# A change to a kernel

A Trainium2 kernel in raw Bass. Each change is traced through the code before it is run; then its result is given, and at the end why.

## The inputs

From the reference program:

~~~python
D_MODEL = 2048
BATCH = 1
SEQ = 256
DEPTH = 1
HEAD_DIM = 128
GRID_W = 64
Q_BLOCK = 128
A_Q_HEADS = 8
A_KV_HEADS = 2
A_GROUP = A_Q_HEADS // A_KV_HEADS
B_HEADS = 8
WIN_ROWS_MAX = 8
WIN_COLS = 16
A_WIDTH = A_Q_HEADS * HEAD_DIM
B_WIDTH = B_HEADS * HEAD_DIM
MIX_WIDTH = A_WIDTH + B_WIDTH
A_KV_WIDTH = A_KV_HEADS * HEAD_DIM
IN_WIDTH = A_WIDTH + 2 * A_KV_WIDTH + 3 * B_WIDTH
D_FF = 4 * D_MODEL
PLE_DIM = 256
ROPE_THETA = 10000.0
ROPE_AXIS_DIM = HEAD_DIM // 2
NORM_EPS = 1e-6
CTX_LEN = 256
D_CONV = D_MODEL // 2
CONV_WIDTH = 31
CONV_PAD = (CONV_WIDTH - 1) // 2
D_HGRN = D_MODEL // 2
HGRN_HEAD_DIM = 128
HGRN_HEADS = D_HGRN // HGRN_HEAD_DIM
HGRN_CHUNK = 64
D_FF_2 = 4 * D_MODEL
N_MOD = 6
EPS = 1e-6
D_IN = 5 * D_HGRN + 2 * D_CONV + 2 * D_MODEL
_drawn_inputs = setup_inputs
def setup_inputs(seed=0):
    out = dict(first_inputs(seed))
    for name, value in second_inputs(seed + 1).items():
        if name != "x":
            out[name + "_2"] = value
    return out
def setup_inputs(seed=0):
    import zlib
    import numpy as np
    out = dict(_drawn_inputs(seed))
    spreads = {}
    factors = {'q_norm': 3.73,
     'k_norm': 3.203,
     'pre_ple_norm': 5.635,
     'ctx_2': 8.0,
     'c_ctx_2': 8.0,
     'b_mod_2': 3.637,
     'norm_pre_mix_2': 5.952,
     'norm_post_mix_2': 7.9,
     'norm_pre_mlp_2': 6.643,
     'norm_post_mlp_2': 7.849,
     'conv_dw_b_2': 64.0,
     'conv_ln_g_2': 64.0,
     'conv_ln_b_2': 200.0,
     'hgrn_lb_logits_2': 8.0,
     'hgrn_norm_g_2': 8.0}
    for name, (base, spread) in spreads.items():
        noise = np.random.default_rng([zlib.crc32(name.encode()), seed]).standard_normal(out[name].shape)
        drawn = base * np.exp(spread * noise) if base else spread * noise
        out[name] = __import__('jax').numpy.asarray(drawn.astype(out[name].dtype))
    for name, factor in factors.items():
        out[name] = (out[name] * factor).astype(out[name].dtype)
    return out
~~~

## The kernel

This version passes the check below. Parts that the changes do not touch are left out, as marked.

~~~python
from contextlib import ExitStack
import numpy as np
import concourse.bass as bass
from concourse import mybir
ALU = mybir.AluOpType
ACT = mybir.ActivationFunctionType
F32 = mybir.dt.float32
F32R = mybir.dt.float32r
I8 = mybir.dt.int8
AX_X = mybir.AxisListType.X
P = 128
T = 256
TH = T // P
# ... lines 14 to 17 left out
GRID = 64
ROWS = T // GRID
# ... lines 20 to 23 left out
RPB_R, RPB_C = 15, 31
WIN = 16
EPS = 1e-6
SCALE = float(HD) ** -0.5
# ... lines 28 to 43 left out
_n = 0
for _g in VEC_GROUPS:
    for _name, _rows in _g:
        COL[_name] = _n
# ... lines 48 to 54 stand in the diff
NORMS = ["norm0", "norm1", "norm2"] + MODS
POSTS = ["post0", "post1", "post2", "post3", "post4"]
ROOTS = ["norm0", "post0", "norm1", "normc", "post1", "norm2", "post2", "norm3", "post3", "norm4", "post4"]
RMS = {k: n for n, k in enumerate(ROOTS)}
WHOLE = {k: n for n, k in enumerate(("norm0", "norm1", "normc", "post1", "norm2"))}
def shape_constants():
    t = np.arange(T)
    n = HD // 4
    freq = (np.float32(10000.0) ** (-np.arange(n, dtype=np.float32) / np.float32(n))).astype(np.float32)
    ar = (t // GRID).astype(np.float32)[:, None] * freq[None]
    ac = (t % GRID).astype(np.float32)[:, None] * freq[None]
    cos = np.concatenate([np.cos(ar), np.cos(ar), np.cos(ac), np.cos(ac)], 1)
    sin = np.concatenate([-np.sin(ar), np.sin(ar), -np.sin(ac), np.sin(ac)], 1)
    rope = np.stack([cos, sin]).astype(np.float32)
    rope = rope.reshape(2, TH, P, HD).transpose(2, 0, 1, 3).reshape(P, -1)
    c = np.arange(P) % GRID
    c0 = np.clip(c - WIN // 2, 0, GRID - WIN)
    kc = np.arange(GRID)
    inside = (kc[None] >= c0[:, None]) & (kc[None] < c0[:, None] + WIN)
    colmask = np.where(inside, 0.0, FAR).astype(np.float32)
    ident = np.eye(P, dtype=np.float32)
    small = np.concatenate([ident, np.ones((P, P), np.float32)], 1)
    j = np.arange(P)[:, None]
    q = np.arange(P)[None]
    split = []
    for m in LEVELS:
        first = np.array([b + i for b in range(0, P, 2 * m) for i in range(m)])
        mid = q // (2 * m) * (2 * m) + m
# ... lines 83 to 97 stand in the diff
        masks.append((s // (2 * m) == tt // (2 * m)) & ((s % (2 * m) < m) != (tt % (2 * m) < m)))
    masks.append(s == tt)
    sums = np.concatenate([x.astype(np.float32) for x in sums], 1)
    masks = np.concatenate([x.astype(np.float32) for x in masks], 1)
    early = np.concatenate([rope, colmask], 1)
    return {"k_small": small, "k_early": np.ascontiguousarray(early),
            "k_sums": np.ascontiguousarray(sums), "k_masks": np.ascontiguousarray(masks)}
def build(nc, I, out):
    ctx = ExitStack()
    with ctx:
        base = nc.sbuf_base + (-nc.sbuf_base) % 64
        limit = nc.sbuf_usable_end
        cursor = [base]
        def at(name, shape, dt, offset):
            size = int(np.prod(shape[1:])) * (1 if dt == I8 else 4)
            assert offset + size <= limit, (name, offset + size, limit)
            return nc.alloc_sbuf_tensor_at(name, shape, dt, offset=offset)
        def sb(name, shape, dt):
            size = int(np.prod(shape[1:])) * (1 if dt == I8 else 4)
            t = at(name, shape, dt, cursor[0])
            cursor[0] += size + (-size) % 32
# ... lines 119 to 121 left out
        K = 1024
        raw = sb("raw", [P, NSLOT, 2, NCH], F32)
        whi_at = cursor[0]
        whi = sb("whi", [P, NSLOT, 2, NCH], F32R)
        wlo_at = cursor[0]
        wlo = sb("wlo", [P, NSLOT, 2, NCH], F32R)
        xhi_at = cursor[0]
        xhi = sb("xhi", [P, KT, T], F32R)
        xlo_at = cursor[0]
        xlo = sb("xlo", [P, KT, T], F32R)
        hhi_at = cursor[0]
        hhi = sb("hhi", [P, KT, T], F32R)
        hlo_at = cursor[0]
        hlo = sb("hlo", [P, KT, T], F32R)
        res_at = cursor[0]
# ... lines 137 to 139 left out
        ones = small[:, P:2 * P]
        cols = sb("cols", [P, NCOL], F32)
        mcol = sb("mcol", [P, 5, KT], F32)
        modT = sb("modT", [P, NMOD * KT, 2], F32)
# ... lines 144 to 149 stand in the diff
        stat = sb("stat", [P, 160], F32)
        ngain_at = cursor[0]
        ngain = sb("ngain", [P, NCH], F32)
        work_at = cursor[0]
# ... lines 154 to 156 left out
        xs = at("xs", [P, TH, D], F32, work_at + 16 * K)
        yrow = at("yrow", [P, TH, D], F32, work_at)
        gbc = at("gbc", [P, D], F32, work_at + 32 * K)
        rrow = at("rrow", [P, TH, NCH], F32, work_at + 32 * K)
        sqrow = at("sqrow", [P, TH, NCH], F32, work_at + 36 * K)
        erow = at("erow", [P, TH, D], F32, work_at + 16 * K)
        trow = at("trow", [P, TH, D], F32, work_at + 16 * K)
        tjunk = at("tjunk", [P, D], F32, work_at + 32 * K)
# ... lines 165 to 167 left out
        gbc4 = at("gbc4", [P, D], F32, work_at + 16 * K)
        ojunk = at("ojunk", [P, TH, NCH], F32, work_at + 24 * K)
        sig = at("sig", [P, TH, NCH], F32, tcol_at)
        rjunk = at("rjunk", [P, TH, NCH], F32, work_at + 44 * K)
        crow = at("crow", [P, TH, D], F32, xhi_at)
        hrow = at("hrow", [P, TH, D], F32, xlo_at)
        prow = at("prow", [P, TH, PLE], F32, work_at + 56 * K)
        vecs = at("vecs", [P, len(VEC_GROUPS), P], F32, work_at + 52 * K)
        xjunk = [at("xjunk0", [P, D], F32, work_at + 4 * K), at("xjunk1", [P, D], F32, work_at + 22 * K)]
        MSLOT = 4
        mraw = at("mraw", [P, MSLOT, 2, NCH], F32, work_at + 40 * K)
# ... lines 179 to 182 left out
        bm = at("bm", [P, TH, B_H, T], F32, work_at + 36 * K)
        NB = B_H * RPB_R * RPB_C
        bias_rows = nc.dram_tensor("bias_rows", (GRID, NB), F32, kind="Internal").ap()
        qkT = at("qkT", [P, 26, T], F32, hhi_at)
        prob = at("prob", [P, 2, TH, T], F32, hhi_at + 26 * K)
        probT = [at("probT0", [P, TH, T], F32, hhi_at + 30 * K), at("probT1", [P, TH, T], F32, work_at + 52 * K)]
        gqk = at("gqk", [P, NA * HD], F32, hhi_at)
        rota = at("rota", [P, 2, SET * HD], F32, hhi_at + 8 * K)
        cv = at("cv", [P, TH, DH], F32, work_at + 32 * K)
        cf = at("cf", [P, 2, TH, DH], F32, work_at)
        lfc = [at("lfc0", [P, TH, DH], F32, work_at + 40 * K), at("lfc1", [P, TH, DH], F32, work_at + 16 * K)]
        S0 = at("S0", [P, 2, DH], F32, work_at + 40 * K)
        lb = at("lb", [P, 2, DH], F32, work_at + 48 * K)
        lt = at("lt", [P, 2, DH], F32, work_at + 40 * K)
        le = at("le", [P, 2, DH], F32, hhi_at + 8 * K)
        mask_rows = at("mask_rows", [P, len(LEVELS) + 1, P], F32, xhi_at)
# ... lines 199 to 202 left out
        cgrow = at("cgrow", [P, 2, TH, NCH], F32, res_at + 8 * K)
        uT = at("uT", [P, HH, T], F32, work_at + 48 * K)
        yT = at("yT", [P, HH, T], F32, res_at + 8 * K)
        ysq = at("ysq", [P, HH, T], F32, res_at)
        uhi = at("uhi", [P, HH, T], F32R, res_at)
        ulo = at("ulo", [P, HH, T], F32R, res_at + 8 * K)
        lnm = at("lnm", [P, T], F32, work_at + 56 * K)
        GW = NCH
        LF = [at("lf0", [P, 2, TH, GW], F32, work_at + 48 * K), at("lf1", [P, 2, TH, GW], F32, hhi_at)]
        LFR = [at("lf0r", [P, 2, TH, GW], F32R, work_at + 48 * K), at("lf1r", [P, 2, TH, GW], F32R, hhi_at)]
        qT = [at("qT0", [P, 2, T], F32, work_at + 56 * K), at("qT1", [P, 2, T], F32, hhi_at + 8 * K)]
        kT = [at("kT0", [P, 2, 2, T], F32, tcol_at), at("kT1", [P, 2, 2, T], F32, hhi_at + 10 * K)]
        qinit = at("qinit", [P, 2, 2, P], F32, hhi_at + 14 * K)
        qfar = at("qfar", [P, 2, 2, P], F32, ngain_at)
        sc = at("sc", [P, 2, 2, TH, P], F32, hlo_at)
# ... lines 218 to 224 stand in the diff
            a, b = max(0, -dd), max(0, dd)
            off = dd if of_input else 0
            if ct < HH // 2:
                return x.rearrange("p (r c) -> p r c", c=GRID)[:, :, a + off:GRID - b + off]
            return x[:, (a + off) * GRID:T + (off - b) * GRID]
# ... lines 230 to 243 stand in the diff
        TB = [4, 5]
        MB = 6
        landed = [sem(f"landed{i}") for i in range(NSLOT)]
        hi_done = sem("hi_done")
        lo_done = sem("lo_done")
        pe_done = sem("pe_done")
# ... lines 250 to 320 left out
        kt_done = sem("kt_done")
# ... lines 322 to 324 left out
        d_done = sem("d_done")
        qk_done = sem("qk_done")
# ... lines 327 to 362 left out
        S = {}
# ... lines 364 to 384 left out
        plan = {}
# ... lines 386 to 400 left out
        stage("pw", 4, 4)
# ... lines 402 to 410 left out
        for name, kinds, c0, per in MOD_PLAN:
            where = [8 * (c0 + j) + u for j, count in enumerate(per) for u in AT[count]]
            assert len(where) == 8 * len(kinds)
            for m, kind in enumerate(kinds):
                both = kind == "b"
                n = n_both if both else n_one
                n_both, n_one = n_both + both, n_one + (not both)
                for r in range(8):
                    a = where[8 * m + r]
                    MOD_AT.setdefault((name, a // 8), {})[a % 8] = len(MODQ)
                    MODQ.append((n, r, n_sum, 2 if both else 1, n_ops))
# ... lines 422 to 433 left out
        def merge(*extras):
            out = {}
            for e in extras:
                for u, f in e.items():
                    out.setdefault(u, []).append(f)
# ... lines 439 to 449 left out
        def slots(table, first, n=8):
            return {s - first: f for s, f in table.items() if first <= s < first + n}
# ... lines 452 to 465 left out
        def _(sp):
# ... lines 467 to 469 left out
            def vector_loads():
                for gi, group in enumerate(VEC_GROUPS):
                    r = 0
                    for name, rows in group if gi else ():
                        if name == "conv_dw_w_2a":
                            src = I["conv_dw_w_2"][0].rearrange("a (b p) -> (a b) p", p=P)[0:128]
                        elif name == "conv_dw_w_2b":
                            src = I["conv_dw_w_2"][0].rearrange("a (b p) -> (a b) p", p=P)[128:248]
                        elif name == "c_ctx_2":
                            src = I[name].rearrange("(b p) -> b p", p=P)
                        else:
                            src = I[name][0].rearrange("(b p) -> b p", p=P)
                        sp.dma_start(vecs[r:r + rows, gi, :], src).then_inc(vec_in, 16)
                        r += rows
            def bias_rows_out():
                sp.dma_start(bias_rows, bass.AP(I["rel_pos_bias"].tensor, 0, [[0, GRID], [1, NB]])).then_inc(bias_copied, 16)
            def head_gains():
                sp.dma_start(gqk[:, 0:A_Q * HD].rearrange("p (h d) -> p h d", d=HD),
                             bass.AP(I["q_norm"].tensor, 0, [[0, P], [0, A_Q], [1, HD]])).then_inc(gqk_in, 16)
                sp.dma_start(gqk[:, A_Q * HD:].rearrange("p (h d) -> p h d", d=HD),
                             bass.AP(I["k_norm"].tensor, 0, [[0, P], [0, A_KV], [1, HD]])).then_inc(gqk_in, 16)
            def tables():
                sp.dma_start(early[:], I["k_early"]).then_inc(early_in, 16)
            def load(src, p, s):
                if not (isinstance(p, int) and p < NSLOT):
                    sp.wait_ge(lo_done, p - (NSLOT - 1))
                sp.dma_start(raw[:, s % NSLOT], src).then_inc(landed[s % NSLOT], 16)
            def chunk(w, p, col, n=8, s=0, extra=()):
                for u in range(n):
                    load(w[:, u, :, bass.ds(col, NCH)], p + u, s + u)
                    if u in extra:
                        extra[u]()
            def bias_load(n):
                r, h = n // B_H, n % B_H
                src = bass.AP(bias_rows.tensor, h * RPB_R * RPB_C + (7 - r) * RPB_C + 15,
                              [[NB - 1, GRID], [RPB_C, ROWS], [1, GRID]])
                dst = bm[GRID * (r % 2):GRID * (r % 2) + GRID, r // 2, h].rearrange("p (a b) -> p a b", a=ROWS)
                sp.dma_start(dst, src).then_inc(bias_in, 16)
# ... lines 508 to 568 left out
        def _(act):
            def split(p, s):
                if isinstance(p, int) and p >= n_pieces:
                    return
                act.wait_ge(landed[s % NSLOT], (p - s % NSLOT) * 4 + 16)
                if not (isinstance(p, int) and p < NSLOT):
                    act.wait_ge(pe_done, p - (NSLOT - 1))
                nc.scalar.activation(whi[:, s % NSLOT], raw[:, s % NSLOT], ACT.Copy).then_inc(hi_done, 1)
            def chunk(p, evac=None, n=8, s=0, extra=(), held=0):
                for u in range(n):
                    if u in extra:
                        extra[u]()
                    if u < n - held:
                        split(p + (3 + u), s + 3 + u)
                if evac:
                    act.wait_ge(pe_done, p + n)
                    evac()
# ... lines 586 to 612 left out
            def c_exps():
                act.wait_ge(vec_cols, 2)
                nc.scalar.activation(stat[:, 64:96], cols[:, COL["c_2"]:COL["c_2"] + 32], ACT.Exp, scale=-1.0).then_inc(c_exp, 1)
# ... lines 616 to 635 left out
            act.wait_ge(pe_done, plan["o"][0])
# ... lines 637 to 642 left out
            def softmax_exp(i):
                act.wait_ge(mx_done, i + 1)
                for th in range(TH):
                    if i < B_H:
                        src, sc = prob[:, i % 2, th], 1.0
                    else:
                        src, sc = ps[:, i % 2, th * T:(th + 1) * T], SCALE
# ... lines 650 to 704 left out
            def mlp(k, u0, scale, extras):
                p0, g0 = plan[k]
                t0 = TG[k][0]
                for i in range(NSB):
                    for j, (kind, c) in enumerate(SEQ):
# ... lines 710 to 724 left out
                        evac = relu if kind == "U" else evac_to(yrow, c * NCH, g) if i == 0 else None
# ... lines 726 to 740 left out
            def mod_high(k, g, dst):
                act.wait_ge(t_free, TG[k][0] + g + 1)
                nc.scalar.activation(dst[:, 2 * g:2 * g + 2], tcol[:, g % 2], ACT.Copy).then_inc(t_hi, 1)
# ... lines 744 to 750 left out
            def lower_bound_in():
                act.wait_ge(m_mul, n_mlp1_ops)
                for n, t in enumerate((lb, lt)):
                    act.dma_start(t[:], bass.AP(I["hgrn_lb_logits_2"].tensor, n * DH, [[0, P], [2 * DH, 2], [1, DH]])).then_inc(lg_in, 16)
            def embedding_in():
# ... lines 756 to 758 left out
                act.dma_start(sums[:].rearrange("p a b -> p (a b)"), I["k_sums"]).then_inc(sums_in, 16)
            def post1_gain():
                act.wait_ge(pe_done, plan["ctx"][0])
# ... lines 762 to 767 left out
            def lb_exps():
                act.wait_ge(lb_diff, 3)
                nc.scalar.activation(le[:], lb[:], ACT.Exp)
                nc.scalar.activation(lt[:], lt[:], ACT.Exp).then_inc(lb_exp, 1)
# ... lines 772 to 774 left out
            def lb_softmax():
                act.wait_ge(lb_log, 1)
                nc.scalar.activation(lb[:], lb[:], ACT.Exp).then_inc(lb_soft, 1)
# ... lines 778 to 784 left out
            def ctx_decay(n):
                act.wait_ge(cs_done, n + 1)
                nc.scalar.activation(lfc[n // 2][:, :, n % 2 * NCH:(n % 2 + 1) * NCH], ps[:, TB[0]:TB[0] + 2], ACT.Exp).then_inc(cs_exp, 1)
# ... lines 788 to 800 left out
            for c in range(5):
                evac = evac_to(cv, c * NCH, ctx_group(c)) if c < 2 else \
                    evac_to(cf[:, (c - 2) // 2], c % 2 * NCH, ctx_group(c), ACT.Exp, -1.0)
                chunk(p0 + 8 * c, evac, extra=slots(ctx_slots, 8 * c))
# ... lines 805 to 837 left out
            for c in range(4):
                chunk(p0 + 8 * c, lambda c=c: gate_out(c, g0 + c), extra=slots(gate_slots, 8 * c))
            chunk(plan["ctxb"][0], evac_to(cf[:, 1], NCH, ctx_group(5), ACT.Exp, -1.0),
                  extra={1: lambda: post2_squares(3), 3: lambda: norm3_squares(0), 4: lambda: norm3_squares(1), 5: lambda: norm3_squares(2),
                         6: lambda: norm3_squares(3), 7: norm3_scale})
            def mask_rows_in():
                act.wait_ge(pe_done, plan["x2"][0])
# ... lines 845 to 849 left out
            def sig_only(dst, col, g):
                def f():
                    for th in range(TH):
                        ins = nc.scalar.activation(dst[:, th, col:col + NCH], ps[:, bank(g) + th], ACT.Sigmoid)
                    ins.then_inc(sig_done, 1)
                return f
            def half_evac(dst, c, g, func=ACT.Copy):
                def f():
                    for th in range(TH):
                        ins = nc.scalar.activation(dst[:, c % 2, th], ps[:, bank(g) + th], func)
# ... lines 860 to 865 left out
            def cast_sums():
                act.wait_ge(cs_done, 4)
                nc.scalar.activation(sums_r[:], sums[:], ACT.Copy).then_inc(sums_cast, 1)
# ... lines 869 to 876 left out
            def forget_out(col_, c, g):
                def f():
                    if c == 2:
                        act.wait_ge(cs_dec, 4)
                    evac_to(rows5[:, RF + (c - 2) // 2], col_, g, ACT.Exp, -1.0)()
                return f
            for c in range(14):
# ... lines 884 to 886 left out
                elif c < 6:
                    f = forget_out(col_, c, g)
                elif c < 10:
                    f = sig_only(rows5[:, RQ + (c - 6) // 2], col_, g)
                elif c < 12:
# ... lines 892 to 896 left out
                chunk(p0 + 8 * c, f, extra=slots(x2_slots, 8 * c))
# ... lines 898 to 921 left out
            def log_forget(hg):
                if hg:
                    act.wait_ge(pe_done, plan["pw"][0])
# ... lines 925 to 928 left out
            def turned_rows(pair, j):
# ... lines 930 to 933 left out
                if pair >= 2:
                    act.wait_ge(qk_done, (pair - 1) * N_S)
                    act.wait_ge(s_done, (pair - 2) * N_S + 1)
                    act.wait_ge(init_done, pair - 1)
                dst = qT[pair % 2][:] if j == 0 else kT[pair % 2][:, j - 1]
                nc.scalar.activation(dst, ps[:, 7 if pair else 6].rearrange("p (a b) -> p a b", a=2), ACT.Copy).then_inc(kt_done, 1)
# ... lines 940 to 945 left out
            early_slots = {0: lambda: centre_taps(0), 5: lambda: u_out(2), 6: lambda: u_out(3),
                           7: lambda: centre_taps(1), 40: ln_means, 42: lambda: log_forget(0), 43: ln_squares,
                           44: lambda: turned_rows(0, 0), 49: lambda: turned_rows(0, 1), 50: lambda: ln_sigmoids(0),
                           51: lambda: ln_sigmoids(1), 52: lambda: ln_affine(0), 53: lambda: ln_affine(1),
                           54: lambda: turned_rows(0, 2), 56: lambda: forget_high(0), 57: ln_high}
            act.wait_ge(masks_done, 1)
            for n, (name, row) in enumerate((("gc", crow), ("gh", hrow))):
# ... lines 953 to 977 stand in the diff
                act.wait_ge(d_done, (pair + 1) * N_E)
                if pair:
                    act.wait_ge(o2_done, pair)
                for hh in range(2):
                    for d in range(2):
                        t = P - 1 if d == 0 else 0
                        ins = nc.scalar.activation(qfar[:, hh, d], qD[:, m % 2, hh, (1 - d) * P:(2 - d) * P], ACT.Copy,
                                                   scale=qinit[:, hh, d, t:t + 1])
# ... lines 986 to 1002 left out
            pw0 = plan["pw"][0]
            for k in range(4):
                exp_step(0, k)
            for pair in range(NPAIR):
                more = pair + 1 < NPAIR
                if more:
                    turned_rows(pair + 1, 0)
                exp_step(pair, 4)
                if more:
                    turned_rows(pair + 1, 1)
# ... lines 1013 to 1022 stand in the diff
                exp_step(pair, 8)
                if more:
# ... lines 1025 to 1038 stand in the diff
                nc.scalar.activation(hhi[:, HH + 2 * g:HH + 2 * g + 2], ps[:, TB[(t0 + g) % 2]].rearrange("p (a b) -> p a b", a=2),
                                     ACT.Copy).then_inc(t_hi, 1)
            def y_high(g):
                t0 = TG["y"][0]
                act.wait_ge(t_done, t0 + g + 1)
                if g == 4:
                    act.wait_ge(pe_done, plan["wo2"][0])
                nc.scalar.activation(hhi[:, 2 * g:2 * g + 2], ps[:, TB[(t0 + g) % 2]].rearrange("p (a b) -> p a b", a=2), ACT.Copy)\
                    .then_inc(t_hi, 1)
            def reload_rows():
                act.wait_ge(pe_done, plan["ho"][0])
                act.dma_start(res[:], scratch).then_inc(reload, 16)
            def gate_row_out(n, j, dst):
                act.wait_ge(gb_done, 4 * n + j + 1)
                nc.scalar.activation(dst[:, j * NCH:(j + 1) * NCH], ps[:, 6 + j % 2], ACT.Copy).then_inc(gb_out, 1)
# ... lines 1054 to 1056 left out
            for c in range(4):
                chunk(pw0 + 4 * c, n=4, extra=slots(pw_slots, 4 * c, 4))
            ho_slots = {4: reload_rows, 8: lambda: y_high(0), 9: lambda: y_high(1), 12: lambda: y_high(2), 13: lambda: y_high(3)}
            for c in range(4):
                chunk(plan["ho"][0] + 4 * c, n=4, extra=slots(ho_slots, 4 * c, 4))
            p0, g0 = plan["wo2"]
            wo_slots = {1: lambda: y_high(4), 2: lambda: y_high(5), 4: lambda: y_high(6), 5: lambda: y_high(7)}
            for c in range(4):
                chunk(p0 + 8 * c, lambda c=c, g=g0 + c: psum_squares("post3", c, g), extra=slots(wo_slots, 8 * c))
# ... lines 1066 to 1082 left out
        def _(pe):
            def turn(t, parts):
                if t >= 2:
                    pe.wait_ge(t_free, t - 1)
                for c, src in parts:
                    ins = nc.tensor.transpose(ps[:, TB[t % 2], c:c + P], src, ident)
# ... lines 1089 to 1092 left out
            def chunk(p, g, hi, lo, n=8, s=0, par=None, inserts=None):
                par = g if par is None else par
                pe.wait_ge(acc_free, g + 1)
                for u in range(n):
                    if inserts and u in inserts:
                        inserts[u]()
                    pe.wait_ge(lo_done, p + (u + 1))
                    for th in range(TH):
                        for k in range(2):
                            kt = 2 * u + k
                            for m, (a, b) in enumerate(((hi, whi), (hi, wlo), (lo, whi))):
                                ins = nc.tensor.matmul(ps[:, bank(par) + th], a[:, kt, th * P:(th + 1) * P],
                                                       b[:, (s + u) % NSLOT, k], start=(kt == 0 and m == 0),
                                                       stop=(kt == 2 * n - 1 and m == 2))
                    ins.then_inc(pe_done, 1)
            def turn_vectors(first, last):
                c = sum(n for group in VEC_GROUPS[:first] for _, n in group)
                for gi, group in enumerate(VEC_GROUPS[first:last], first):
# ... lines 1111 to 1147 left out
            def turn_heads(g, a, b):
                turn(t0 + g, [(j * T + th * P, proj[:, th, c:c + HD]) for j, c in enumerate((a, b)) for th in range(TH)])
# ... lines 1150 to 1222 left out
            def mlp(k, u0, extras):
                p0, g0 = plan[k]
                t0 = TG[k][0]
                for i in range(NSB):
                    for j, (kind, c) in enumerate(SEQ):
# ... lines 1228 to 1239 left out
                        st = (xhi, xlo) if kind == "U" else (hhi, hlo)
                        n = len(SEQ) * i + j
                        chunk(p0 + 8 * n, g0 + n, *st,
                              inserts=merge(extras.get(n, {}), {3: turn_hidden} if j and SEQ[j - 1][0] == "U" else {},
                                            {6: hidden_ready} if kind == "D" and c == 0 else {}, sum_inserts(k, n)))
# ... lines 1245 to 1256 left out
            def context_sums(n):
# ... lines 1258 to 1264 left out
                own = sums[:, SUF_EX if d == 0 else PRE_EX]
# ... lines 1266 to 1287 left out
            for c in range(5):
                chunk(p0 + 8 * c, g0 + c, xhi, xlo, inserts=slots(ctx_slots, 8 * c))
# ... lines 1290 to 1294 left out
            for c in range(4):
                chunk(p0 + 8 * c, g0 + c, hhi, hlo, inserts=slots(gate_slots, 8 * c))
# ... lines 1297 to 1299 left out
            def looped(name, pairs, n=8, st=(hhi, hlo), first=0):
                p0, g0 = plan[name]
                with pe.Fori(0, pairs) as i:
                    for c in (first, first + 1):
# ... lines 1304 to 1316 left out
            for c in range(4):
                chunk(p0 + 8 * c, g0 + c, hhi, hlo, inserts=slots(x2_slots, 8 * c))
            looped("x2", 4, first=4)
            chunk(p0 + 8 * 12, g0 + 12, hhi, hlo)
            def turn_pair(t, src, kt):
                turn(t, [(j * T + th * P, src[:, th, (kt + j) * P:(kt + j + 1) * P]) for j in range(2) for th in range(TH)])
# ... lines 1323 to 1363 left out
            early_slots = {3: lambda: u_turn(2), 4: lambda: u_turn(3), 38: ln_sums, 42: lambda: row_turn(0, 0), 44: ln_variance,
                           46: lambda: row_turn(0, 1), 47: ln_spread, 50: lambda: row_turn(0, 2)}
            for n, name in enumerate(("gc", "gh")):
                pn, gn = plan[name]
# ... lines 1368 to 1374 stand in the diff
                    pe.wait_ge(d_done, e - 1)
                elif e == 1:
                    pe.wait_ge(acc_free, plan["pw"][1] + 2)
                else:
                    pe.wait_ge(sums_cast, 1)
                    pe.wait_ge(t_free, TG["u"][0] + 4)
                if k == 0:
                    pe.wait_ge(lf_lo, pair + 1)
                def parts(hh, d, th):
# ... lines 1384 to 1396 stand in the diff
                            for n, w in enumerate(parts(hh, d, d)):
                                ins = nc.tensor.matmul(ps[:, b, (2 * hh + d) * P:(2 * hh + d + 1) * P], w,
                                                       sums_r[:, (PRE_IN, SUF_IN)[d]], start=n == 0, stop=n == 1)
                ins.then_inc(e_done, 1)
            def score_step(pair, j):
                m = pair * N_S + j
                pe.wait_ge(qk_done, m + 1)
                if m >= 2:
                    pe.wait_ge(s_free, m - 1)
                o, k = ps[:, 2 + m % 2], kD[:, m % 2]
                q = qT[pair % 2] if SSTEPS[j] == "diag" else qD[:, m % 2]
                for hh in range(2):
                    for n in range(2):
                        t = 1 - n if SSTEPS[j] == "cross" else n
                        ins = nc.tensor.matmul(o[:, (2 * hh + n) * P:(2 * hh + n + 1) * P], k[:, hh, n * P:(n + 1) * P],
                                               q[:, hh, t * P:(t + 1) * P], start=True, stop=True)
                ins.then_inc(s_done, 1)
            def out_pair(pair):
                pe.wait_ge(init_done, pair + 1)
                pe.wait_ge(s_free, (pair + 1) * N_S)
                if pair:
                    pe.wait_ge(oc_done, pair)
                for th in range(TH):
                    for hh in range(2):
                        c = (2 * pair + hh) * HD
                        o = ps[:, 6, (th * 2 + hh) * HD:(th * 2 + hh + 1) * HD]
                        terms = [((qinit, qfar)[th][:, hh, 0], S0[:, 0, c:c + HD]),
                                 ((qfar, qinit)[th][:, hh, 1], S0[:, 1, c:c + HD]),
                                 (sc[:, pair % 2, hh, th], rows5[:, RV, th, c:c + HD]),
                                 (cross[:, pair % 2, hh, 1 - th], rows5[:, RV, 1 - th, c:c + HD])]
                        for k, (w, v) in enumerate(terms):
                            ins = nc.tensor.matmul(o, w, v, start=k == 0, stop=k == 3)
                ins.then_inc(o2_done, 1)
            for k in range(4):
                sums_step(0, k)
# ... lines 1432 to 1465 stand in the diff
            def y_turn(g):
                pe.wait_ge(merged, g // 2 + 1)
                turn_pair(TG["y"][0] + g, crow, 2 * g)
            def gate_row(n, k, j):
# ... lines 1470 to 1480 left out
            p0, g0 = plan["pw"]
            pw_slots = {2: lambda: o2_turn(0), 3: lambda: o2_turn(1), 5: lambda: o2_turn(2), 6: lambda: o2_turn(3),
                        8: lambda: gate_row(0, 3, 0), 9: lambda: gate_row(0, 3, 1), 12: lambda: gate_row(0, 3, 2), 13: lambda: gate_row(0, 3, 3)}
            for c in range(4):
                chunk(p0 + 4 * c, g0 + c, uhi, ulo, n=4, inserts=slots(pw_slots, 4 * c, 4))
# ... lines 1486 to 1489 left out
            for c in range(4):
                chunk(p0 + 4 * c, g0 + c, hhi[:, HH:KT], hlo[:, HH:KT], n=4, inserts=slots(ho_slots, 4 * c, 4))
# ... lines 1492 to 1510 left out
        def _(dve):
# ... lines 1512 to 1516 left out
            def split(p, s):
                if isinstance(p, int) and p >= n_pieces:
                    return
                dve.wait_ge(hi_done, p + 1)
                nc.vector.tensor_tensor(wlo[:, s % NSLOT], raw[:, s % NSLOT], whi[:, s % NSLOT].bitcast(F32), ALU.subtract)\
                    .then_inc(lo_done, 1)
            def chunk(p, evac=None, n=8, s=0, extra=(), held=0):
                for u in range(n):
                    if u in extra:
                        extra[u]()
                    if u < n - held:
                        split(p + (3 + u), s + 3 + u)
                if evac:
                    dve.wait_ge(pe_done, p + n)
                    evac()
# ... lines 1532 to 1570 left out
            split(0, 0)
            x_low(1)
            split(1, 1)
            x_low(2)
            split(2, 2)
            in_extra = {0: {1: lambda: x_low(3), 2: lambda: x_low(4), 3: lambda: x_low(5), 4: lambda: x_low(6), 5: lambda: x_low(7),
                            6: x_mean_square}, 1: {4: other_columns}, 3: {1: silu_columns}}
            def rotate(n):
# ... lines 1579 to 1611 left out
                return dict(enumerate([squares, mean_squares, norm_heads, gain, by_cos, lambda: by_sin(0), lambda: by_sin(1), total]))
# ... lines 1613 to 1718 left out
            def mlp(k, extras):
                p0, g0 = plan[k]
                t0, h0 = TG[k]
                for i in range(NSB):
                    for j, (kind, c) in enumerate(SEQ):
# ... lines 1724 to 1735 left out
                        chunk(p0 + 8 * n, down if kind == "D" and i else None,
# ... lines 1737 to 1764 left out
            def scaled_row(k, src, dst):
                dve.wait_ge(rstd_done, RMS[k] + 1)
                nc.vector.tensor_scalar(dst[:, 1], src[:, 1], stat[:, 9:10], None, ALU.mult).then_inc(S["xm", k], 1)
# ... lines 1768 to 1836 left out
            for c in range(5):
                chunk(p0 + 8 * c, extra=merge(slots(ctx_slots, 8 * c), ctx_forget(c - 1) if c > 2 else {}, slots(low2, 8 * c)))
# ... lines 1839 to 1861 left out
            for c in range(4):
                chunk(p0 + 8 * c, extra=merge(ctx_forget(4) if c == 0 else {}, slots(gate_slots, 8 * c)))
# ... lines 1864 to 1877 left out
            for c in range(14):
# ... lines 1879 to 1891 left out
                chunk(p0 + 8 * c, silu if 6 <= c < 10 else None,
                      extra=merge(slots(x2_slots, 8 * c), ctx_forget(5) if c == 1 else x_forget() if 3 <= c <= 6 else
                                  {3: gate_conv} if c == 13 else {}))
            wcol = lambda tap, ct: cols[:, COL["conv_dw_w_2a"] + tap * HH + ct:COL["conv_dw_w_2a"] + tap * HH + ct + 1]
            def taps(first, count):
                for n in range(first, first + count):
# ... lines 1898 to 1929 left out
            early_slots = {1: lambda: taps(0, 4), 2: lambda: gate_conv(13), 41: ln_centre, 46: ln_mean_square, 49: ln_scale, 55: ln_silu,
                           58: lambda: forget_low(0), 59: ln_low}
            for s in range(3, 38):
                early_slots[s] = lambda n=4 * (s - 2): taps(n, 4)
            assert 4 * (37 - 2) + 4 == len(TAPS_OF)
# ... lines 1935 to 1946 stand in the diff
                if kind == "diag":
# ... lines 1948 to 1972 stand in the diff
                if m:
                    dve.wait_ge(s_free, m)
                if j == 0 and pair >= 2:
                    dve.wait_ge(o2_done, pair - 1)
                b = ps[:, 2 + m % 2].rearrange("p (a b) -> p a b", b=P)
                to = sc[:, pair % 2].rearrange("p h t n -> p (h t) n")
                if kind == "diag":
                    ins = nc.vector.tensor_copy(to, b)
                elif kind == "cross":
                    ins = nc.vector.tensor_copy(cross[:, pair % 2].rearrange("p h d n -> p (h d) n"), b)
                else:
                    ins = nc.vector.copy_predicated(to, masks[:, LEVELS.index(kind)].unsqueeze(1).to_broadcast([P, 4, P]), b)
                ins.then_inc(s_free, 1)
            def first_queries(pair):
                dve.wait_ge(d_done, (pair + 1) * N_E)
                dve.wait_ge(far_done, pair + 1)
                nc.vector.tensor_tensor(qinit[:], qT[pair % 2][:].rearrange("p h (d c) -> p h d c", d=2), qinit[:], ALU.mult)\
# ... lines 1990 to 1998 left out
            for pair in range(NPAIR):
                for j in range(N_S):
# ... lines 2001 to 2003 left out
                    elif pair:
                        keep_step(pair - 1, N_S - 1)
# ... lines 2006 to 2009 left out
                        forget_low(pair + 1)
                    if pair and j == 6:
                        out_gated(pair - 1)
# ... lines 2013 to 2019 stand in the diff
                nc.vector.tensor_tensor(hlo[:, HH + 2 * g:HH + 2 * g + 2], ps[:, TB[(t0 + g) % 2]].rearrange("p (a b) -> p a b", a=2),
                                        hhi[:, HH + 2 * g:HH + 2 * g + 2].bitcast(F32), ALU.subtract).then_inc(t_free, 1)
            def y_low(g):
# ... lines 2023 to 2026 left out
            def gated_by(name, dst, extras, add_to=None):
                p0, g0 = plan[name]
                dve.wait_ge(acc_free, g0 + 2)
                for c in range(4):
                    def f(c=c):
                        s = slice(c * NCH, (c + 1) * NCH)
                        nc.vector.tensor_tensor(dst[:, :, s], ps[:, bank(g0 + c):bank(g0 + c) + 2], dst[:, :, s], ALU.mult).then_inc(acc_free, 1)
                        if add_to is not None:
                            dve.wait_ge(acc_free, g0 + c + 3)
                            nc.vector.tensor_tensor(add_to[:, :, s], add_to[:, :, s], dst[:, :, s], ALU.add).then_inc(merged, 1)
                    chunk(p0 + 4 * c, f, n=4, extra=slots(extras, 4 * c, 4))
            gated_by("pw", crow, {0: lambda: out_mean_squares(3), 3: lambda: out_gated(3), 4: lambda: o2_low(0), 5: lambda: o2_low(1),
# ... lines 2039 to 2042 left out
            for c in range(4):
                chunk(p0 + 8 * c, lambda c=c, g=g0 + c: psum_gain("post3", c, g), extra=slots(wo_slots, 8 * c))
# ... lines 2045 to 2072 left out
        def _(pool):
# ... lines 2074 to 2117 left out
            def keys(hg):
# ... lines 2119 to 2124 left out
            keys(0)
            pool.wait_ge(ln_ms, 1)
            nc.gpsimd.tensor_tensor(stat[:, 50:52], stat[:, 48:50], stat[:, 128:130], ALU.pow).then_inc(ln_pow, 1)
            keys(1)
# ... lines 2129 to 2141 left out
def kernel(**inputs):
# ... lines 2143 to 2145 left out
    arrays = {name: np.ascontiguousarray(inputs[name]) for name in INPUTS}
    arrays.update(shape_constants())
    I = {name: nc.dram_tensor(name, a.shape, mybir.dt.from_np(a.dtype), kind="ExternalInput").ap()
         for name, a in arrays.items()}
    out = nc.dram_tensor("out", (1, T, D), F32, kind="ExternalOutput").ap()
# ... lines 2151 to 2153 left out
~~~

## The check

Each version is built for the chip and then run in the instruction-level simulator with its race detector on. The run must end, and the outputs must be finite and agree with the reference within bounds. A version can fail by a data race, a semaphore race, a deadlock, NaN or inf, wrong values, a read of memory that it has not written, or a refusal by the build. The simulator fills memory that was never written with NaN and refuses most reads of bytes that still belong to an earlier tile. The race detector takes semaphore waits and drains, with what follows from them, as order. Queue order serves between TensorE's matmuls and transposes, except in the row-tile case below; on another engine it does not order a compute instruction's write after an earlier compute instruction's read, whatever the distance. It also counts as data races, when nothing orders them, two engines on one PSUM bank and 32-partition quadrant, reads included; two matmuls from different row tiles of one tiling mode into one bank and quadrant; and two Pool instructions in which different Q7 cores both read or both write the same 16 partitions, the cores being counted from each operand's start partition. A wait on an engine's compute instruction covers its earlier compute instructions. Most reads of SBUF or PSUM bytes last written under another tensor's name are refused, padding included.

## Change 1, to the kernel above

~~~diff
--- before.py
+++ after.py
@@ -48,7 +48,7 @@
         _n += _rows
 NCOL = _n
 LEVELS = [64, 32, 16, 8, 4, 2, 1]
-N_SUMS = 2 * (len(LEVELS) - 1) + 8
+N_SUMS = 18
 NHEAD = B_H + A_Q
 HEAD_KT = [A_Q + h for h in range(B_H)] + list(range(A_Q))
 MODS = ["normc", "norm3", "norm4"]
@@ -83,15 +83,13 @@
         second = q >= mid
         fwd = np.where(second, (j >= mid) & (j <= q), (j > q) & (j < mid))
         bwd = np.where(second, (j >= mid) & (j < q), (j >= q) & (j < mid))
-        split.append((fwd[:, np.concatenate([first, first + m])], bwd[:, np.concatenate([first + m, first])]))
+        split.append((fwd[:, np.concatenate([first, first + m])], bwd[:, np.concatenate([first, first + m])]))
     pre_in, suf_ex, suf_in, pre_ex = (np.broadcast_to(x, (P, P)) for x in (j <= q, j > q, j >= q, j < q))
     sums = []
-    for a in range(0, len(LEVELS) - 1, 2):
-        for d in range(2):
-            sums += [split[a][d], split[a + 1][d]]
+    for d in range(2):
+        sums += [split[a][d] for a in range(4)]
     for d, cross in enumerate(((suf_ex, pre_in), (suf_in, pre_ex))):
-        for th in range(TH):
-            sums += [split[-1][d], cross[th]]
+        sums += [cross[0]] + [split[a][d] for a in range(4, len(LEVELS))] + [cross[1]]
     s, tt = j, q
     masks = []
     for m in LEVELS:
@@ -144,6 +142,7 @@
         lev_at = cursor[0]
         sums = sb("sums", [P, N_SUMS, P], F32)
         sums_r = at("sums_r", [P, N_SUMS, P], F32R, lev_at)
+        cursor[0] += 2 * P * 4
         masks = sb("masks", [P, len(LEVELS) + 1, P], I8)
         tcol_at = cursor[0]
         tcol = sb("tcol", [P, 2, 2, T], F32)
@@ -218,7 +217,7 @@
         cross = at("cross", [P, 2, 2, 2, P], F32, hlo_at + 4 * K)
         kD = at("kD", [P, 2, 2, T], F32, hlo_at + 8 * K)
         qD = at("qD", [P, 2, 2, T], F32, hlo_at + 12 * K)
-        dec = [at("dec%d" % n, [P, 2, 4, 2 * TH, P // 2], F32, a + 8 * K) for n, a in enumerate((whi_at, wlo_at))]
+        dec = [at("dec%d" % n, [P, 4, 4, 2 * TH, P // 2], F32, a) for n, a in enumerate((whi_at, wlo_at))]
         TAPS_OF = [(ct, sg * dd) for dd in range(1, TAPS // 2 + 1) for sg in (1, -1) for ct in range(HH // 2)]
         TAPS_OF += [(ct, sg * dd) for dd in range(1, ROWS) for sg in (1, -1) for ct in range(HH // 2, HH)]
         def tap_part(x, ct, dd, of_input):
@@ -230,14 +229,14 @@
         scratch = nc.dram_tensor("x_mid", (P, TH, D), F32, kind="Internal").ap()
         e_scratch = nc.dram_tensor("e_mid", (P, TH, D), F32, kind="Internal").ap()
         NPAIR = HH // 2
-        ESTEPS = [("level", u, h) for u in range(4) for h in range(2)] + [("init", 0, 0)]
+        ESTEPS = [("level", g, h, th) for g in range(2) for h in range(2) for th in range(TH)] + [("init", 0, 0, 0)]
         SSTEPS = ["diag"] + LEVELS + ["cross"]
         N_E, N_S = len(ESTEPS), len(SSTEPS)
-        PRE_IN, SUF_EX, SUF_IN, PRE_EX = (12 + 2 * k + 1 for k in (1, 0, 2, 3))
-        def sums_of(u, d, th):
-            return 2 * (2 * u + d) if u < 3 else 12 + 2 * (2 * d + th)
+        SUF_EX, PRE_IN, SUF_IN, PRE_EX = 8, 12, 13, 17
+        def sums_of(g, d, th):
+            return 4 * d if g == 0 else 8 + 5 * d + th
         def level_of(j):
-            return (j - 1) // 2, (j - 1) % 2
+            return (j - 1) // 4, (j - 1) % 4
         def pair_cols(pair):
             return slice(2 * pair * HD, 2 * (pair + 1) * HD)
         ps = ctx.enter_context(nc.psum_tensor("ps", [P, 8, NCH], F32))
@@ -953,25 +952,29 @@
                 pn, gn = plan[name]
                 for c in range(4):
                     chunk(pn + 8 * c, evac_to(row, c * NCH, gn + c, ACT.Sigmoid), extra=slots(early_slots, 32 * n + 8 * c),
-                          held=1 if n and c == 3 else 0)
+                          held=3 if n and c == 3 else 0)
             def exp_step(pair, k):
-                kind, u, h = ESTEPS[k]
+                kind, g, h, th = ESTEPS[k]
                 e = pair * N_E + k
                 b = EBANK[e % 2]
                 act.wait_ge(e_done, e + 1)
                 if kind == "level":
-                    if pair == 0 and u < 2:
-                        act.wait_ge(pe_done, plan["pw"][0])
-                    elif h == 0:
-                        before = (pair, u - 2) if u >= 2 else (pair - 1, u + 2)
-                        act.wait_ge(qk_done, before[0] * N_S + 2 * before[1] + 3)
-                    src = ps[:, b:b + 2].rearrange("p t (l c) -> p t l c", c=P // 2)
-                    dst = dec[u % 2][:].rearrange("p l r k c -> p k (l r) c")[:, 2 * h:2 * h + 2]
+                    if k % 4 == 0:
+                        if pair == 0:
+                            act.wait_ge(pe_done, plan["pw"][0])
+                        else:
+                            act.wait_ge(qk_done, (pair - 1) * N_S + 5 if g == 0 else pair * N_S)
+                    src = ps[:, b:b + 2].rearrange("p d (i c) -> p d i c", c=P // 2)
+                    dst = dec[g][:].rearrange("p l (s d) k c -> p d (l s) k c", d=2)[:, :, :, 2 * h + th]
+                    if g and th == 0:
+                        nc.scalar.activation(dst[:, :, 0:6], src[:, :, 2:8], ACT.Exp)
+                        nc.scalar.activation(dst[:, :, 6:8], src[:, :, 0:2], ACT.Exp).then_inc(d_done, 1)
+                    else:
+                        nc.scalar.activation(dst, src, ACT.Exp).then_inc(d_done, 1)
                 else:
                     if pair:
                         act.wait_ge(o2_done, pair)
-                    src, dst = ps[:, b], qinit[:].rearrange("p h d c -> p (h d c)")
-                nc.scalar.activation(dst, src, ACT.Exp).then_inc(d_done, 1)
+                    nc.scalar.activation(qinit[:].rearrange("p h d c -> p (h d c)"), ps[:, b], ACT.Exp).then_inc(d_done, 1)
             def far_queries(pair):
                 m = pair * N_S + N_S - 1
                 act.wait_ge(qk_done, m + 1)
@@ -1013,10 +1016,11 @@
                 exp_step(pair, 5)
                 if more:
                     turned_rows(pair + 1, 2)
+                exp_step(pair, 6)
+                if more:
                     forget_high(pair + 1)
                 if pair:
                     out_scaled(pair - 1)
-                exp_step(pair, 6)
                 exp_step(pair, 7)
                 if pair == 0:
                     log_forget(1)
@@ -1025,14 +1029,14 @@
                     exp_step(pair + 1, 0)
                     exp_step(pair + 1, 1)
                 else:
-                    act.wait_ge(qk_done, pair * N_S + 7)
-                    split(pw0 + 2, 2)
+                    act.wait_ge(qk_done, pair * N_S + 5)
+                    for n in range(3):
+                        split(pw0 + n, n)
                 far_queries(pair)
                 if more:
                     exp_step(pair + 1, 2)
+                    exp_step(pair + 1, 3)
                 out_squares(pair)
-                if more:
-                    exp_step(pair + 1, 3)
             def o2_high(g):
                 t0 = TG["o2"][0]
                 act.wait_ge(t_done, t0 + g + 1)
@@ -1368,7 +1372,7 @@
                 for c in range(4):
                     chunk(pn + 8 * c, gn + c, hhi, hlo, inserts=slots(early_slots, 32 * n + 8 * c))
             def sums_step(pair, k):
-                kind, u, h = ESTEPS[k]
+                kind, g, h, t_ = ESTEPS[k]
                 e = pair * N_E + k
                 b = EBANK[e % 2]
                 if e >= 2:
@@ -1384,13 +1388,11 @@
                     c, c2 = (2 * pair + hh) * HD, (pair % 2 * 2 + hh) * HD
                     return rows5r[:, RF + d, th, c:c + HD], LFR[pair // 2][:, d, th, c2:c2 + HD]
                 if kind == "level":
-                    for th in range(TH):
-                        out_of = ps[:, b + th].rearrange("p (l r c) -> p l r c", l=2, r=4)
-                        for d in range(2):
-                            m = sums_of(u, d, th)
-                            for n, w in enumerate(parts(h, d, th)):
-                                ins = nc.tensor.matmul(out_of[:, :, 0:4:3] if d == 0 else out_of[:, :, 1:3], w,
-                                                       sums_r[:, m:m + 2].rearrange("p l (r c) -> p l r c", r=2), start=n == 0, stop=n == 1)
+                    for d in range(2):
+                        m = sums_of(g, d, t_)
+                        for n, w in enumerate(parts(h, d, t_)):
+                            ins = nc.tensor.matmul(ps[:, b + d], w, sums_r[:, m:m + 4].rearrange("p l c -> p (l c)"),
+                                                   start=n == 0, stop=n == 1)
                 else:
                     for hh in range(2):
                         for d in range(2):
@@ -1432,34 +1434,26 @@
             for pair in range(NPAIR):
                 more = pair + 1 < NPAIR
                 score_step(pair, 0)
+                sums_step(pair, 4)
                 if more:
                     row_turn(pair + 1, 0)
                 score_step(pair, 1)
-                sums_step(pair, 4)
+                sums_step(pair, 5)
                 if more:
                     row_turn(pair + 1, 1)
                 score_step(pair, 2)
-                sums_step(pair, 5)
+                sums_step(pair, 6)
                 if more:
                     row_turn(pair + 1, 2)
                 score_step(pair, 3)
-                sums_step(pair, 6)
+                sums_step(pair, 7)
                 score_step(pair, 4)
-                sums_step(pair, 7)
-                score_step(pair, 5)
                 sums_step(pair, 8)
-                score_step(pair, 6)
-                if more:
-                    sums_step(pair + 1, 0)
-                score_step(pair, 7)
-                if more:
-                    sums_step(pair + 1, 1)
-                score_step(pair, 8)
-                if more:
-                    sums_step(pair + 1, 2)
+                for n in range(4):
+                    score_step(pair, 5 + n)
+                    if more:
+                        sums_step(pair + 1, n)
                 out_pair(pair)
-                if more:
-                    sums_step(pair + 1, 3)
             def o2_turn(g):
                 pe.wait_ge(on_done, g + 1)
                 turn_pair(TG["o2"][0] + g, rows5[:, RQ], 2 * g)
@@ -1935,12 +1929,14 @@
             for n, name in enumerate(("gc", "gh")):
                 pn, gn = plan[name]
                 for c in range(4):
-                    chunk(pn + 8 * c, extra=slots(early_slots, 32 * n + 8 * c), held=1 if n and c == 3 else 0)
+                    chunk(pn + 8 * c, extra=slots(early_slots, 32 * n + 8 * c), held=3 if n and c == 3 else 0)
             def decay_step(pair, j):
                 m, kind = pair * N_S + j, SSTEPS[j]
                 b = m % 2
                 if m >= 2:
                     dve.wait_ge(s_done, m - 1)
+                elif m == 0:
+                    dve.wait_ge(pe_done, plan["pw"][0])
                 if pair and j == 1:
                     dve.wait_ge(far_done, pair)
                 q, k = qT[pair % 2], kT[pair % 2]
@@ -1948,25 +1944,26 @@
                     dve.wait_ge(kt_done, 3 * pair + 3)
                     nc.vector.tensor_tensor(kD[:, b], k[:, 0], k[:, 1], ALU.add).then_inc(qk_done, 1)
                     return
-                u, l = level_of(j)
-                dve.wait_ge(d_done, pair * N_E + 2 * u + 2)
-                e = dec[u % 2]
+                g, l = level_of(j)
+                dve.wait_ge(d_done, pair * N_E + 4 * g + 4)
+                e = dec[g]
                 if kind == "cross":
                     halves = e[:, l].rearrange("p r (h t) c -> p h t r c", t=TH)
                     two = lambda x: x.rearrange("p h (a c) -> p h a c", a=2)
                     for d in range(2):
                         far, near = slice(d * P, (d + 1) * P), slice((1 - d) * P, (2 - d) * P)
-                        planes = (lambda t: halves[:, :, t, 0:4:3]) if d == 0 else (lambda t: halves[:, :, t, 1:3])
+                        planes = lambda t: halves[:, :, t, d:4:2]
                         nc.vector.tensor_tensor(two(kD[:, b, :, far]), two(k[:, d, :, far]), planes(d), ALU.mult)
                         ins = nc.vector.tensor_tensor(two(qD[:, b, :, near]), two(q[:, :, near]), planes(1 - d), ALU.mult)
                     ins.then_inc(qk_done, 1)
                     return
                 width = 2 * TH * P // 2
-                decays = lambda first: bass.AP(e, (4 * l + first) * width, [[8 * width, P], [kind, width // kind], [width, 2], [1, kind]])
+                decays = lambda first, apart: bass.AP(e, (4 * l + first) * width,
+                                                      [[16 * width, P], [kind, width // kind], [apart * width, 2], [1, kind]])
                 blocks = lambda x: x.rearrange("p h (b s i) -> p (h b) s i", s=2, i=kind)
                 keys = bass.AP(k, 0, [[4 * T, P], [2 * kind, width // kind], [2 * T + kind, 2], [1, kind]])
-                nc.vector.tensor_tensor(blocks(kD[:, b]), keys, decays(0), ALU.mult)
-                nc.vector.tensor_tensor(blocks(qD[:, b]), blocks(q[:]), decays(2), ALU.mult).then_inc(qk_done, 1)
+                nc.vector.tensor_tensor(blocks(kD[:, b]), keys, decays(0, 3), ALU.mult)
+                nc.vector.tensor_tensor(blocks(qD[:, b]), blocks(q[:]), decays(1, 1), ALU.mult).then_inc(qk_done, 1)
             def keep_step(pair, j):
                 m, kind = pair * N_S + j, SSTEPS[j]
                 dve.wait_ge(s_done, m + 1)
@@ -2013,7 +2010,8 @@
             keep_step(NPAIR - 1, N_S - 1)
             first_queries(NPAIR - 1)
             pw0 = plan["pw"][0]
-            split(pw0 + 2, 2)
+            for n in range(3):
+                split(pw0 + n, n)
             def o2_low(g):
                 t0, h0 = TG["o2"]
                 dve.wait_ge(t_hi, h0 + g + 1)
~~~

### Trace

1. The diff in order.
- Tables: `N_SUMS` goes from 20 to 18. The backward split columns are reordered, and the list of sum matrices is rebuilt.
- Space: `cursor[0] += 2 * P * 4` follows `sums`.
- `dec0`/`dec1` become [P,4,4,4,64] at `whi_at`/`wlo_at`, with no 8 KiB offset.
- `ESTEPS` is (group, head, half), and `sums_of`, `level_of` and the cross indices change.
- ACT: `held=3`, `exp_step` rewritten, order of steps 6 and 3 moved, three late splits.
- PE: `sums_step` writes one bank per direction, and the order of score and sum steps changes.
- DVE: `held=3`, a `pe_done` wait at m == 0, new decay access patterns, three late splits.

2. Table count. The first loop adds 2 x 4 = 8 and the second 2 x (1+3+1) = 10, so 18 in all. Direction 0 gives 8 = suf_ex, 9..11 = splits 4..6, 12 = pre_in. Direction 1 gives 13 = suf_in, 14..16 = splits, 17 = pre_ex. The constants 8, 12, 13, 17 agree. `sums_of(1,d,th)` = 8+5d+th gives windows 8..11, 9..12, 13..16, 14..17, all inside 18. Space: 18 x 512 + 1024 = 10240 bytes, equal to the former 20 x 512, so later addresses stay put.

3. PE output. `ps[:, b + d]` takes 4 x 128 = 512 fp32, exactly one bank. Each direction has its own bank and its two matmuls use start then stop, so one group's start cannot clear the other's written bits; the Trainium skill's PSUM page gives the bank as that clear's extent in the free dimension. Both operands remain F32R.

4. Does the rotated window land correctly? For g=1, th=0 the bank holds cross, L4, L5, L6, as i = 0..7 halves of 64. ACT copies i 2..7 to 0..5 and i 0..1 to 6..7, so local level 3 is cross. For th=1 the bank already holds L4, L5, L6, cross. In `dst`, l has stride 1024 and s has 512, so (l s) merges to stride 512, count 8; d has stride 256. After the `2 * h + th` index both operands have three free dimensions of 2, 8 (or 6, 2) and 64.

5. Do DVE's planes match? Plane r = 2s+d: 0 is fwd first half, 1 bwd first, 2 fwd second, 3 bwd second, with backward columns now [first, first+m]. Keys need fwd on the first half and bwd on the second: planes 0 and 3, `decays(0, 3)`. Queries need planes 1 and 2, `decays(1, 1)`. Partition step is 16 x 256 = 4096 = 4*4*4*64. For kind=64 the counts are 4, 2, 64; for kind=1 they are 256, 2, 1; the furthest plane index is 4*3+3 = 15. Cross at j=8 gives (1,3); `d:4:2` picks (0,2) or (1,3), the two halves of that direction. Keys take th=d: suf_ex for d=0, pre_ex for d=1. Queries take pre_in and suf_in. These agree with the earlier pairing.

6. Does dec collide with weights? Each dec is 4096 x 4 = 16 KiB, all four slots of whi or wlo. The last `gh` chunk starts at pw0-8, and with held=3 it splits u = 0..4, pieces pw0-5..pw0-1. PE therefore sees lo_done = pw0 and completes. ACT's k=0 waits `act.wait_ge(pe_done, plan["pw"][0])`, as does k=4, before writing either dec.

7. Reuse of dec. For pair 1, k=0 waits qk_done 5 (diag and four g=0 levels), and k=4 waits 9 (everything in pair 0). The same expressions give 23 and 27 for pair 3. In the first pair, level j=1 waits d_done 4 and j=5 waits d_done 8; those cover all four (h, th) columns of each plane. A wait on the second of ACT's two activations covers the first.

8. Late splits. ACT waits qk_done 9*pair+5 and writes whi 0..2, when dec0's reads are complete. DVE writes wlo after reading dec1 itself, and queue order does not serve there. `keep_step(NPAIR - 1, N_S - 1)` waits s_done for the cross score, whose PE instruction waited qk_done from that read, so a semaphore chain exists. Slot 3 is pw0+3 in the next chunk, behind the same waits. Readers then find whi and wlo written under their own names.

9. The shortened hold also removes DVE waits that kept the diag write to kD (hlo_at+8K) behind PE's hlo reads. The old split of pw0+1 depended on pe_done pw0-2. The new `elif m == 0: dve.wait_ge(pe_done, plan["pw"][0])` replaces it. ACT writes to hhi in the loop (`qT1`, `kT1`) follow its own pe_done wait in exp_step(0,0).

10. Deadlock, pair 0 into pair 1. PE: score 4 (qk 5), sums 8, score 5 (qk 6, needing exp 7), sums(1,0) needing d_done 8, score 6, sums(1,1) needing 9, score 7, sums(1,2) needing 10, score 8, sums(1,3) needing 11, then out_pair. ACT supplies exp 7, exp 8, exp(1,0), exp(1,1) before `far_queries`. The exp(1,0) guard is qk 5. `far_queries` needs qk 9, whose decay waits s_done 7, score 6, and that is not behind ACT's later work. exp(1,2) and exp(1,3) then follow, and decay(1,1) gets d_done 13. The printed waits contain no cycle; pairs 1 to 3 shift by 9.

11. Helpers placed in the loops. `forget_high` now follows exp 6, whose sums come right after score 2, on which the row turn already depended. sums(p+1,0) needs lf_lo after score 5 rather than 6. The index for `forget_low` is left out; at j = 6 the preceding keep(5) needs only score 5. `out_scaled(pair-1)` stands before exp 7, and decay j=5 now needs exp 7, whereas it formerly needed only exp 5. The DVE position of the mean squares it depends on is left out. A call after decay 5 would stall; the printed text does not establish one.

12. SP loads. Pieces pw0..pw0+3 need lo_done at most pw0, which is available. pw0+4 now waits until after the loop; any SP work placed behind it is not printed.

13. PSUM handoff: sums step e waits d_done e-1, so the two banks of step e-2 have been read by ACT. Nine steps per pair keep the parity alternating as before.

14. Weighing: layouts, counts and chains agree in every printed place. The riskiest new access is the dec overlay on all weight slots; it is closed by `act.wait_ge(pe_done, plan["pw"][0])`, by `act.wait_ge(qk_done, pair * N_S + 5)`, and for wlo by the final keep step. The remaining risk is a stall through `out_scaled` or `forget_low` at an unseen index. The forecast is a pass.

Verdict before the run: it passes the check (chance of passing: 82 in 100).

### Result

The version passed the check. It also gave the right result on a Trainium2 chip.

## Why change 1 passed

A near version failed with a data race:

~~~text
RaceCondition: Single-core race (core 0)
WRITE(kD_130) without proper synchronization with prior op READ(hlo_55) which is PE instruction #8101, but this WRITE is only synchronized with PE instructions through #8098.
Prior Instruction I-14579 :  PE Matmult out=[dt.float32@ps_set:[[4096, 128], [1, 512]]] in=[dt.float32r@whi_50_set:[[4096, 128], [1, 512]], dt.float32r@hlo_55_set+2048:[[4096, 128], [1, 128]]] start_tensor_calc=False stop_tensor_calc=False tile_size=(128, 128) tile_position=(0, 0) 
[cut]
~~~

From that version to this one:

~~~diff
--- before.py
+++ after.py
@@ -1936,4 +1936,6 @@
                 if m >= 2:
                     dve.wait_ge(s_done, m - 1)
+                elif m == 0:
+                    dve.wait_ge(pe_done, plan["pw"][0])
                 if pair and j == 1:
                     dve.wait_ge(far_done, pair)
~~~

The tightest place is the first score operand. `kD` lies at `hlo_at + 8 * K`, over `hlo` k-tiles 8 to 11. The diag step writes `kD[:, 0]`, which covers k-tiles 8 and 9. PE reads those as piece pw0-4 of the last `gh` chunk.

With `held=3` the last DVE split before the loop is piece pw0-1. It waits for ACT's split, and that waits only for `pe_done` = pw0-4, so the order ends with piece pw0-5. The near version's message shows this. PE is covered through #8098, and the unordered read is #8101 at `hlo_55_set+2048`. Offset 2048 is k-tile 8. Three matmuls per k-tile and half make #8101 the first `(lo, whi)` product of piece pw0-4.

The added `elif m == 0: dve.wait_ge(pe_done, plan["pw"][0])` waits for the whole chunk, so it also covers `kD[:, 1]` and `qD`. Before the change, `held=1` let DVE split pw0+1 first, which carried `pe_done` = pw0-2 and so covered piece pw0-4.

The deciding rule, that a write needs a semaphore chain from another engine's earlier read, comes from the stated check and the message. The Trainium skill's overview likewise calls unsynced concurrent access to the same memory a real hazard.

The trace in hindsight. The forecast was right. Step 9 decided it: it saw that the changed hold removed the wait on PE's `hlo` reads and named the line that replaced it. Its "pe_done pw0-2" recounts correctly, since piece pw0+1 less 3 is pw0-2. Its word "shortened" is wrong, since `held` rises from 1 to 3 and so holds back more splits, but its conclusion stands. The 10240 bytes, the dec strides and planes, and the `qk_done` values 5, 9, 23 and 27 also hold. Step 11 rested on the unprinted places of `forget_low` and the mean squares, and step 12 on unprinted SP work. The pass settles both doubts: neither stalls. Step 14 ranked the `dec` overlay as riskiest, while the near run broke at the `kD` overlay of step 9.

To carry over. When weight splits are held back to free their slots for other data, list every buffer whose reuse relied on the removed splits' waits, including buffers outside those slots, and recount how far the remaining wait reaches into the reader's last chunk.
